# A change to a kernel

A Trainium2 kernel in raw Bass. Each change is traced through the code before it is run; then its result is given, and at the end why.

## The inputs

From the reference program:

~~~python
D_MODEL = 1024
BATCH = 1
SEQ = 512
DEPTH = 2
CHUNK = 64
N_MIXERS = 2
POOL_WINDOWS = (2, 4, 8, 16)
N_POOL_GROUPS = len(POOL_WINDOWS)
POOL_GROUP_DIM = D_MODEL // N_POOL_GROUPS
CONV_WIDTH = 3
D_FF = ((8 * D_MODEL // 3 + 255) // 256) * 256
N_SUB = 3
N_MOD = 3
RMS_EPS = 1e-6
N_POOL_LAYERS = (DEPTH + 1) // 2
N_CONV_LAYERS = DEPTH // 2
DEPTH_2 = 1
D_MIX = D_MODEL
SB_HEADS = 8
SB_HEAD_DIM = 64
D_SB = SB_HEADS * SB_HEAD_DIM
D_RG = D_MIX - D_SB
RG_BLOCKS = 8
RG_BLOCK_DIM = D_RG // RG_BLOCKS
CONV_WIDTH_2 = 4
RG_C = 8.0
D_IN_PROJ = 3 * D_SB + 2 * D_RG
Q_BLOCK = 128
PEER_HEADS = 8
PEER_N_KEYS = 128
PEER_N_EXPERTS = PEER_N_KEYS * PEER_N_KEYS
PEER_D_KEY = 256
PEER_HALF = PEER_D_KEY // 2
PEER_TOPK = 16
TOKEN_CHUNK = 128
EPS = 1e-6
_drawn_inputs = setup_inputs
def setup_inputs(seed=0):
    out = dict(first_inputs(seed))
    for name, value in second_inputs(seed + 1).items():
        if name != "x":
            out[name + "_2"] = value
    return out
def setup_inputs(seed=0):
    import zlib
    import numpy as np
    out = dict(_drawn_inputs(seed))
    spreads = {}
    factors = {'q_norm_2': 5.19,
     'k_norm_2': 5.398,
     'rg_b_a_2': 32.041,
     'rg_b_x_2': 8.0,
     'out_norm_sb_2': 9.241,
     'out_norm_rg_2': 9.088,
     'norm_ffn_2': 9.897}
    for name, (base, spread) in spreads.items():
        noise = np.random.default_rng([zlib.crc32(name.encode()), seed]).standard_normal(out[name].shape)
        drawn = base * np.exp(spread * noise) if base else spread * noise
        out[name] = __import__('jax').numpy.asarray(drawn.astype(out[name].dtype))
    for name, factor in factors.items():
        out[name] = (out[name] * factor).astype(out[name].dtype)
    return out
~~~

## The kernel

This version passes the check below. Parts that the changes do not touch are left out, as marked.

~~~python
import concourse.bass as bass
from concourse import mybir
import numpy as np
F32 = mybir.dt.float32
F32R = mybir.dt.float32r
BF16 = mybir.dt.bfloat16
U32 = mybir.dt.uint32
ALU = mybir.AluOpType
ACT = mybir.ActivationFunctionType
AXX = mybir.AxisListType.X
P = 128
T = 512
D = 1024
KT = D // P
FF = 2816
FT = FF // P
# ... lines 17 to 30 left out
NORM_TILES = (8, 8, 8, 8, 8, 8, 8, 8, 0, 0, 8)
ALL_NORMS = (0, 1, 2, 3, 4, 5, 6, 7, 10)
SQ_NORMS = (0, 1, 2, 3, 4, 5, 6, 10)
SPLIT_NORMS = (0, 2, 3, 4, 5, 7, 10)
# ... lines 35 to 51 stand in the diff
N_GROUPS = _at
SMALL = {}
_at = 0
for _name, _n in (("ada_b", 18 * KT), ("norm_g", 6 * KT), ("pool_scale", KT),
# ... lines 56 to 61 left out
for _name, _n in (("norm_mix", KT), ("q_gain", 1), ("k_gain", 1), ("conv_w2", 16), ("conv_b2", 4),
                  ("b_a", 4), ("b_x", 4), ("lam", 4), ("out_gain", KT), ("norm_ffn", KT),
                  ("zero2", KT), ("eps2", 1)):
# ... lines 65 to 67 left out
HEADS = 8
# ... lines 69 to 72 left out
CT = 4
N_PLAIN = 5
BLK, MASK, MEAN_H, IDENT, IOTA = range(N_PLAIN)
TRI, ONES, IDENT_R, FAR = range(4)
AB_COLS = 768
AB_OFF = {1: (0, 384), 3: (384, 512), 2: (512, 768)}
PH = 8
HP = 2 * PH
NK = 128
TOP = 16
# ... lines 83 to 103 left out
UNITS = []
for _h in range(0, HEADS, 2):
    UNITS += [("outer", ((_h, 1, 0), (_h, 3, 384))), ("outer", ((_h + 1, 1, 0), (_h + 1, 3, 384))),
              ("middle", ((_h, 2, 0), (_h + 1, 2, 256))),
# ... lines 108 to 114 stand in the diff
    return c if i is None else i * m + c
def tiles_before(norms, n):
    return sum(NORM_TILES[m] for m in norms if m < n)
def scaled_before(n):
    return KT * XS_NORMS.index(n)
def build(nc, stream, ada, c_rows, smalls, consts, bands_in, smalls2, consts2, keys, u_rows, xin, out):
    KB = 1024
    def place(name, kib, shape, dt):
        return nc.alloc_sbuf_tensor_at(name, shape, dt, offset=base + int(kib * KB))
# ... lines 124 to 161 left out
    gain_sq = place("gain_sq", 98.28125, [P, KT], F32)
    sqsum_g = place("sqsum_g", 123.5, [P, T], F32)
    final_std = place("final_std", 200, [P, T], F32)
    shifts = place("shifts", 98.875, [P, KT, 2], F32R)
# ... lines 166 to 171 stand in the diff
    q_scaled = place("q_scaled", 196, [P, 2, T], F32)
    bands_raw = place("bands_raw", 88, [P, 4, 2 * BAND], F32)
    bands = place("bands", 187.5, [P, 4, 2 * BAND], F32R)
    wide_hi = place("wide_hi", 195.5, [P, KT, P], F32R)
# ... lines 176 to 186 left out
    q_hi = place("q_hi", 100, [P, CT, T], F32R)
    q_lo = place("q_lo", 108, [P, CT, T], F32R)
    k_hi = place("k_hi", 116, [P, CT, T], F32R)
    k_lo = place("k_lo", 124, [P, CT, T], F32R)
# ... lines 191 to 208 left out
    ab_hi = [place(f"ab_hi{a}", at_kb, [P, 2, AB_COLS], F32R) for a, at_kb in enumerate((80, 88))]
    ab_hi_first = place("ab_hi_first", 148, [P, 2, AB_COLS], F32R)
    ab_lo = [place(f"ab_lo{a}", at_kb, [P, 2, AB_COLS], F32R) for a, at_kb in enumerate((168, 174))]
# ... lines 212 to 219 left out
    sq_plain = place("sq_plain", 203.25, [P, N_PLAIN, P], F32)
# ... lines 221 to 262 left out
    we = [place(f"we{s}", at_kb, [P, 2, TD], F32R) for s, at_kb in enumerate((190, 193, 196, 164))]
# ... lines 264 to 269 left out
    psum = [nc.alloc_psum_tensor(f"bank{b}", [P, T], F32) for b in range(8)]
    sems = {}
    def sem(name):
        if name not in sems:
            sems[name] = nc.alloc_semaphore(name)
        return sems[name]
# ... lines 276 to 278 left out
    lo_ready = sem("lo_ready")
# ... lines 280 to 288 left out
    shift_hi_ready = sem("shift_hi_ready")
    shifts_ready = sem("shifts_ready")
    shift_turned = sem("shift_turned")
    pair_scaled = sem("pair_scaled")
# ... lines 293 to 298 stand in the diff
    hhi_ready = sem("hhi_ready")
    h_ready = sem("h_ready")
    silu_ready = sem("silu_ready")
    u_mul = sem("u_mul")
# ... lines 303 to 349 left out
    gelu_ready = sem("gelu_ready")
    rg_done = sem("rg_done")
    vhi_ready = sem("vhi_ready")
    v_ready = sem("v_ready")
    v_done = sem("v_done")
    z_ready = sem("z_ready")
# ... lines 356 to 361 left out
    w32_ready = sem("w32_ready")
    w_ready = sem("w_ready")
    pv_done = sem("pv_done")
    o_ready = sem("o_ready")
# ... lines 366 to 406 left out
    def S2(name, k=0, n=1):
        return small2[:, SMALL2[name] + k:SMALL2[name] + k + n]
# ... lines 409 to 429 left out
    with nc.Block() as block:
        @block.sync
        def _(sp):
            sp.dma_start(small[:, :], smalls).then_inc(const_landed, 16)
            sp.dma_start(mean_d[:, :], consts[:, 0:P]).then_inc(const_landed, 16)
            def load(c, i, m):
                s = c % R
                if c >= R:
                    sp.wait_ge(lo_ready, at(c - R + 1, i, m))
# ... lines 439 to 458 left out
        def _(pool):
            def lo(c, i, m):
                s = c % R
                pool.wait_ge(hi_ready, at(c + 1, i, m))
                pool.tensor_tensor(wlo[:, s, :, :], raw[:, s, :, :], whi[:, s, :, :].bitcast(F32),
                                   ALU.subtract).then_inc(lo_ready, 1)
# ... lines 465 to 474 left out
            pool.wait_ge(rstd_ready, ALL_NORMS.index(7) + 1)
# ... lines 476 to 500 left out
        def _(act):
            def hi(c, i=None, m=0):
# ... lines 503 to 508 left out
                act.activation(whi[:, s, :, :], raw[:, s, :, :], ACT.Copy).then_inc(hi_ready, 1)
# ... lines 510 to 515 left out
            def square(n, k, src=x, t0=0):
# ... lines 517 to 523 left out
                act.activation(sq[:, k % 2, :], src[:, t0 + k, :], ACT.Square).then_inc(sq_ready, 1)
            def scaled_high(n, k):
# ... lines 526 to 530 left out
                act.activation(xs_hi[n][:, k, :], x[:, k, :], ACT.Copy, scale=scale_of(n, k)).then_inc(xs_hi_ready, 1)
            def norm(n, h_out, src=x, t0=0, squared=0, ahead=None):
# ... lines 533 to 536 left out
                act.wait_ge(ms_ready if n else sq_used, ALL_NORMS.index(n) if n else KT)
                act.activation(std[:, :], psum[7][:, :], ACT.Sqrt, bias=S("eps") if n < 7 else S2("eps2")).then_inc(std_ready, 1)
# ... lines 539 to 544 left out
            def h_high(n, k):
                act.activation(hhi[:, k, :], plain(n)[:, k, :], ACT.Identity, bias=shift_of(n, k)).then_inc(hhi_ready, 1)
            def ffn(q):
                g0 = SEG[f"ffn{q}_in"][0]
                it0 = ADA_AT.get(q)
                def tile(j, i, units=False):
# ... lines 551 to 558 left out
                    if q and t == FT * q:
                        act.wait_ge(pair_scaled, 2 * DEFERRED.index(SUB_NORM[q]) + 1)
                        act.activation(silu[:, 0, :], u32[:, 1, :], ACT.Silu, bias=turned_shift[:, 0:1]).then_inc(silu_ready, 1)
# ... lines 562 to 564 left out
                    act.activation(uhi[:, j, :] if i is None else uhi[:, bass.ds(i * BODY + j, 1), :].rearrange("p a t -> p (a t)"), u32[:, j % 2, :], ACT.Copy).then_inc(uhi_ready, 1)
# ... lines 566 to 575 left out
                if q == 3:
                    act.wait_ge(mod_ready, 18)
                    act.dma_start(small2[:, :], smalls2).then_inc(const2_landed, 16)
                    act.dma_start(sq_plain[:, :, :], consts2[:, 0:N_PLAIN, :]).then_inc(const2_landed, 16)
                    act.dma_start(round_raw[:, :], consts2[:, N_PLAIN:, :].rearrange("p a n -> p (a n)")).then_inc(const2_landed, 16)
                    act.wait_ge(const2_landed, 48)
                    act.activation(sq_round[:, :, :].rearrange("p a n -> p (a n)"), round_raw[:, :], ACT.Copy).then_inc(const2_ready, 1)
# ... lines 583 to 585 left out
                for half in range(2):
                    c = g1 + half * (FT // 2) + LOOK
                    hi(c)
                    if q == 0:
# ... lines 590 to 593 left out
                        else:
                            act.wait_ge(const_landed, 64)
                            act.wait_ge(u_ready, FT)
                            act.activation(bands[:, :, :], bands_raw[:, :, :], ACT.Copy).then_inc(bands_hi, 1)
# ... lines 598 to 620 left out
            for half in range(2):
                act.activation(wide_out[:, half * T:(half + 1) * T], psum[6 + half][:, :], ACT.Copy).then_inc(wide_copied, 1)
            act.wait_ge(ms_ready, ALL_NORMS.index(1))
            act.activation(tok_std[:, :], psum[3][:, 0:2 * TT], ACT.Sqrt, bias=S("eps")).then_inc(std_ready, 1)
            hi(SEG["pool"][0] + LOOK)
            for half in range(2):
                for tt in range(TT):
                    act.wait_ge(pool_z, TT * half + tt + 1)
                    act.activation(z_hi[:, tt, half * T:(half + 1) * T], z32[:, tt, :], ACT.Copy).then_inc(pool_hi, 1)
# ... lines 630 to 637 left out
            def conv_tile(j, i):
# ... lines 639 to 644 left out
                if j == 0:
                    act.wait_ge(pair_scaled, 2 * DEFERRED.index(4) + 1)
                    act.activation(cgate[:, 0, :], cv[:, 1, :], ACT.Identity, bias=turned_shift[:, 0:1]).then_inc(cgate_ready, 1)
                else:
                    act.activation(cgate[:, j % 2, :], psum[3 * (j % 2)][:, :], ACT.Copy).then_inc(cgate_ready, 1)
# ... lines 650 to 652 left out
                act.activation(yhi[:, j, :], y32[:, j % 2, :], ACT.Copy).then_inc(yhi_ready, 1)
# ... lines 654 to 666 left out
            act.wait_ge(ms_ready, ALL_NORMS.index(7))
            act.activation(std[:, :], psum[6][:, :], ACT.Sqrt, bias=S("eps_sq")).then_inc(std_ready, 1)
            act.activation(final_std[:, :], psum[7][:, :], ACT.Sqrt, bias=S("eps")).then_inc(std_ready, 1)
# ... lines 670 to 674 left out
            def q_std(t):
# ... lines 676 to 678 left out
                act.activation(qstd[:, :], psum[6 + t % 2][:, :], ACT.Sqrt, bias=S2("eps2")).then_inc(qstd_ready, 1)
            def q_round(t):
                act.wait_ge(qn_ready, t + 1)
                dst = q_hi if t < CT else k_hi
                act.activation(dst[:, t % CT, :], qn[:, t % 2, :], ACT.Copy).then_inc(qhi_ready, 1)
            def round_xc(c):
                act.wait_ge(xc_ready, c + 1)
                act.activation(xc_hi[:, c, :], xc[:, c, :], ACT.Copy).then_inc(xc_hi_ready, 1)
            for t in range(2 * CT):
# ... lines 688 to 691 left out
                else:
                    act.wait_ge(pair_scaled, 2 * DEFERRED.index(7) + t + 1)
                act.activation(qsq[:, t % 2, :], psum[QK_BANK[t]][:, :] if t >= 2 else q_scaled[:, t, :], ACT.Square).then_inc(qsq_ready, 1)
# ... lines 695 to 700 left out
            for c in range(CT):
# ... lines 702 to 709 left out
                act.activation(xpad[:, c % 2, 8:8 + T], psum[XR_BANK[c]][:, :], ACT.Copy).then_inc(xpad_ready, 1)
# ... lines 711 to 719 left out
            def sigmoids(c):
# ... lines 721 to 725 left out
                act.activation(r_gate[:, c, :], psum[b][:, :], ACT.Sigmoid, bias=S2("b_a", c)).then_inc(gates_ready, 1)
                act.activation(i_gate[:, c, :], psum[b + 1][:, :], ACT.Sigmoid, bias=S2("b_x", c)).then_inc(gates_ready, 1)
# ... lines 728 to 738 left out
            for c in range(CT):
                act.wait_ge(a_ready, c + 1)
                act.activation(r_gate[:, c, :], a_dec[:, c, :], ACT.Square).then_inc(a_ready, 1)
            hi(v0 + 2)
            for c in range(CT):
                act.wait_ge(rg_neg, c + 1)
                act.activation(r_gate[:, c, :], tanh_a[:, c, :], ACT.Sqrt, scale=-1.0).then_inc(rg_root, 1)
            hi(v0 + 3)
            for c in range(CT):
                act.wait_ge(pe_groups, gr_group(c) + 1)
                act.activation(gelu_out[:, c, :], psum[GR_BANK[c]][:, :], ACT.Gelu_apprx_tanh).then_inc(gelu_ready, 1)
            act.wait_ge(q_ready, 2 * CT)
            def round_values(st):
                if st < CT - 1:
                    act.wait_ge(v_done, st + 1)
                else:
                    act.wait_ge(pe_groups, v0 + CT)
                act.activation(v_hi[:, st, :], psum[V_BANK[st]][:, :], ACT.Copy).then_inc(vhi_ready, 1)
            act.preload_act_table_set("natural_log_exp_and_others")
            steps = [0]
            def weights(u):
# ... lines 760 to 762 left out
                act.activation(w32[:, u % 2, :], psum[Z_BANK[u % ZN]][:, :], ACT.Exp).then_inc(w32_ready, 1)
            def square_out(j):
                k = OUT_ORDER[j]
                if k < CT:
# ... lines 767 to 779 stand in the diff
                if u >= 2:
                    act.wait_ge(l_ready, u - 1)
                for src, func, kw in ((psum[Z_BANK[u % ZN]][:, :], ACT.Abs, {}), (sp[:, u % 2, :], ACT.Exp, {"scale": -1.0}),
                                      (sp[:, u % 2, :], ACT.Ln, {"bias": one_col[:, :]})):
                    act.activation(sp[:, u % 2, :], src, func, **kw).then_inc(lnx_step, 1)
                    steps[0] += 1
                    if func == ACT.Abs and u >= LAG:
# ... lines 787 to 805 stand in the diff
            for c in range(KT):
                if c:
                    hi(g0 + c + LOOK)
                    square(10, c - 1)
# ... lines 810 to 813 left out
            for t in range(HP):
# ... lines 815 to 818 left out
                if t >= 2:
# ... lines 820 to 822 left out
                    act.activation(qt32[:, t % 2, :], psum[QUERY_BANK[t % 4]][:, :], ACT.Copy).then_inc(query_copied, 1)
                if t == 1:
                    act.wait_ge(h_turned, 1)
                    for half in range(2):
                        act.activation(h_row[:, half * T:(half + 1) * T], psum[6 + half][:, :], ACT.Copy).then_inc(h_row_ready, 1)
# ... lines 828 to 841 left out
            def columns_run(m0, n):
                if m0 == 0:
                    for m in range(4):
                        column(m, None)
                    m0, n = 4, n - 4
                with act.Fori(0, n // 4) as i:
                    for m in range(m0, m0 + 4):
                        column(m, i)
            def weigh(c):
# ... lines 851 to 854 left out
                for k in range(TC):
                    ins = act.activation(hot_w[:, s, k, :], hot_m[:, s, k, :], ACT.Copy, scale=pick_w[:, TC * c + k:TC * c + k + 1])
                ins.then_inc(weights_ready, 1)
            def take_rows(c):
                act.wait_ge(hot_used, c + 1)
                for half in range(2):
                    k = TC * (c % CHUNKS) + 4 * half
                    act.activation(spread[:, :, k:k + 4],
                                   psum[2 * (c % 2) + half][:, :].rearrange("p (m t) -> p m t", t=4), ACT.Copy).then_inc(spread_ready, 1)
# ... lines 864 to 869 left out
            for j in range(DT):
# ... lines 871 to 882 left out
                for k in range(GAPS[j] - 4 * (j == DT - 1)):
                    for p in (2 * k, 2 * k + 1):
                        if j < DT - 1 and p < PIECES:
                            rows = slice(PIECE * p, PIECE * p + PIECE)
# ... lines 887 to 902 left out
            def out_step(m, i=None):
# ... lines 904 to 910 left out
                act.activation(we[m % WSLOTS][:, 0, :], we32[:, m % 2, :], ACT.Copy).then_inc(we_hi_ready, 1)
# ... lines 912 to 931 left out
            for half in range(2):
                act.activation(y[:, 0, half * T:(half + 1) * T], psum[half][:, :], ACT.Copy).then_inc(y0_ready, 1)
# ... lines 934 to 938 left out
            for tt in range(1, TT):
                act.wait_ge(y_sums, tt)
                act.activation(y[:, tt, T:D], psum[2 * tt + 1][:, :], ACT.Copy).then_inc(y_right, 1)
        @block.vector
        def _(dve):
# ... lines 944 to 950 left out
            def ada_finish(it, i=None, m=0):
                dve.wait_ge(ada_used, at(KT * (it + 1), i, KT * m))
                cols = mod[:, it * KT:(it + 1) * KT] if i is None else mod[:, bass.ds(i * KT + it * KT, KT)]
                bias = S("ada_b", it * KT, KT) if i is None else small[:, bass.ds(i * KT + (SMALL["ada_b"] + it * KT), KT)]
                dve.tensor_tensor(cols, ada_dot[:, :], bias, ALU.add).then_inc(mod_ready, 1)
# ... lines 956 to 984 left out
            def inverse_root(n):
                dve.wait_ge(std_ready, ALL_NORMS.index(n) + 1)
                dve.reciprocal(rstd[:, :], std[:, :]).then_inc(rstd_ready, 1)
                dve.wait_ge(rstd_ready, ALL_NORMS.index(n) + 1)
            def split_shift(n):
                shift = mod[:, 3 * n * KT:(3 * n + 1) * KT]
                dve.tensor_copy(shifts[:, :, 0], shift).then_inc(shift_hi_ready, 1)
                dve.wait_ge(shift_hi_ready, DEFERRED.index(n) + 1)
# ... lines 993 to 997 left out
            def scale_pair(n, to, banks, groups):
                dve.wait_ge(pe_groups, groups)
                if n < 6:
                    halves = psum[6][:, 0:4].rearrange("p (g a) -> p a g", a=2)
                    dve.tensor_copy(turned_shift[:, :], halves[:, 1, :]).then_inc(shift_turned, 1)
                    dve.wait_ge(shift_turned, 2 * DEFERRED.index(n) + 1)
                    dve.tensor_tensor(turned_shift[:, :], turned_shift[:, :], halves[:, 0, :], ALU.add).then_inc(shift_turned, 1)
                    dve.wait_ge(shift_turned, 2 * DEFERRED.index(n) + 2)
# ... lines 1006 to 1045 left out
            def ffn(q):
# ... lines 1047 to 1049 left out
                def tile(j, i):
                    g = g0 + 2 * j
                    t = FT * q + j
                    if q and t == FT * q:
                        dve.wait_ge(uhi_ready, t)
                        scale_pair(n, (u32[:, 1, :], u32[:, 0, :]), (4, 5), g + 2)
                        dve.wait_ge(pair_scaled, 2 * DEFERRED.index(n) + 2)
# ... lines 1057 to 1161 left out
            dve.wait_ge(std_ready, ALL_NORMS.index(1) + 1)
            dve.reciprocal(tok_rstd[:, :], tok_std[:, :]).then_inc(rstd_ready, 1)
            dve.wait_ge(rstd_ready, ALL_NORMS.index(1) + 1)
# ... lines 1165 to 1198 left out
            dve.wait_ge(pair_scaled, 2 * DEFERRED.index(4) + 2)
# ... lines 1200 to 1233 left out
            dve.wait_ge(std_ready, ALL_NORMS.index(6) + 1)
            dve.reciprocal(rstd[:, :], std[:, :]).then_inc(rstd_ready, 1)
            dve.wait_ge(rstd_ready, ALL_NORMS.index(6) + 1)
            norm_rest(7, rooted=True)
            scale_pair(7, (q_scaled[:, 0, :], q_scaled[:, 1, :]), (4, 5), SEG["qk"][0] + 2)
            dve.wait_ge(pair_scaled, 2 * DEFERRED.index(7) + 2)
            dve.wait_ge(std_ready, ALL_NORMS.index(7) + 1)
            dve.reciprocal(final_std[:, :], final_std[:, :]).then_inc(rstd_ready, 1)
            dve.memset(xpad[:, :, 0:8], 0.0).then_inc(setup_done, 1)
            def q_low(t):
                dve.wait_ge(qhi_ready, t + 1)
                a, b = (q_hi, q_lo) if t < CT else (k_hi, k_lo)
                dve.tensor_tensor(b[:, t % CT, :], qn[:, t % 2, :], a[:, t % CT, :].bitcast(F32), ALU.subtract).then_inc(q_ready, 1)
            for t in range(2 * CT):
# ... lines 1248 to 1254 left out
                gain = dk(5)[:, 0:1] if t < CT else S2("k_gain")
# ... lines 1256 to 1265 left out
            for c in range(CT):
                dve.wait_ge(xpad_ready, c + 1)
                row = xpad[:, c % 2, :]
                xchained(dve.tensor_scalar(cx[:, 0, :], row[:, 8:8 + T], S2("conv_w2", 3 * CT + c), S2("conv_b2", c), ALU.mult, ALU.add))
                xchained(dve.scalar_tensor_tensor(cx[:, 1, :], row[:, 7:7 + T], S2("conv_w2", 2 * CT + c), cx[:, 0, :], ALU.mult, ALU.add))
                xchained(dve.scalar_tensor_tensor(cx[:, 0, :], row[:, 6:6 + T], S2("conv_w2", CT + c), cx[:, 1, :], ALU.mult, ALU.add))
                dve.scalar_tensor_tensor(xc[:, c, :], row[:, 5:5 + T], S2("conv_w2", c), cx[:, 0, :], ALU.mult, ALU.add).then_inc(xc_ready, 1)
# ... lines 1273 to 1286 left out
            def rg_times_gelu(c):
                dve.wait_ge(gelu_ready, c + 1)
                dve.wait_ge(rg_done, c + 1)
                dve.tensor_tensor(o[:, CT + c, :], o[:, CT + c, :], gelu_out[:, c, :], ALU.mult).then_inc(rg_out, 1)
            def values_low(st):
                dve.wait_ge(rg_done, st + 1)
                dve.wait_ge(vhi_ready, st + 1)
                dve.tensor_tensor(v_lo[:, st, :], psum[V_BANK[st]][:, :], v_hi[:, st, :].bitcast(F32), ALU.subtract).then_inc(v_ready, 1)
            def take_o(h):
# ... lines 1296 to 1301 stand in the diff
                    dve.wait_ge(pv_done, u - 1)
# ... lines 1303 to 1316 stand in the diff
                    hi, lo = (z[:, h % 2, 0:T] for z in (highs_of(h), ab_lo[a]))
                elif kind == "middle":
                    buf = buf.rearrange("p (a n) -> p a n", a=2)
                    hi, lo = (z[:, :, T:AB_COLS] for z in (highs_of(h), ab_lo[a]))
                else:
                    hi, lo = (z[:, h % 2, :] for z in (whole_hi, whole_lo))
                if kind == "whole":
                    if h >= 2:
                        dve.wait_ge(expo_ready, LAST_OF_HEAD[h - 2] + 1)
                elif h >= 4:
                    dve.wait_ge(expo_ready, LAST_OF_HEAD[h // 2 * 2 - 3] + 1)
# ... lines 1328 to 1333 left out
                if u in OUT_LOW_AT:
                    c = SEG["mix_out"][0] + OUT_LOW_AT[u]
                    dve.wait_ge(hi_ready, c + 1)
                    dve.tensor_tensor(wlo[:, c % R, :, :], raw[:, c % R, :, :], whi[:, c % R, :, :].bitcast(F32),
                                      ALU.subtract).then_inc(lo_ready, 1)
            def out_low(j):
                k = OUT_ORDER[j]
                dve.wait_ge(xs_hi_ready, scaled_before(8) + j + 1)
# ... lines 1342 to 1351 stand in the diff
            out_low(KT - 1)
            for r, half in enumerate((1, 0)):
                dve.wait_ge(out_std_ready, r + 1)
                dve.reciprocal(out_rstd[half][:, :], out_std[:, half, :]).then_inc(mix_step, 1)
            dve.wait_ge(mix_step, 2)
            g0 = SEG["mix_out"][0]
            for g in range(KT):
                sb, rg = psum[SB_BANK[g % 4]][:, :], psum[RG_BANK[g % 4]][:, :]
# ... lines 1360 to 1377 left out
            dve.wait_ge(pair_scaled, 2 * (DEFERRED.index(10) - 1) + 2)
            dve.tensor_copy(iota_b[:, :], sq_plain[:, IOTA, :]).then_inc(iota_ready, 1)
# ... lines 1380 to 1419 left out
            for z, (a0, a1, n) in enumerate(PAIRS):
                sel(dve.tensor_scalar(row_at[:, a0:a1], iota_b[:, a0:a1], float(n), float(PAIR_AT[z] - a0 * n), ALU.mult, ALU.add))
            up = SEG["up"][0]
            def lo(c, i=None, m=0):
                s = c % R
                dve.wait_ge(hi_ready, at(c + 1, i, m))
                dve.tensor_tensor(wlo[:, s, :, :], raw[:, s, :, :], whi[:, s, :, :].bitcast(F32), ALU.subtract).then_inc(lo_ready, 1)
# ... lines 1427 to 1442 left out
            def take_turned(j):
                cols = slice(j * P, (j + 1) * P)
# ... lines 1445 to 1447 left out
            def best_pairs(tt):
# ... lines 1449 to 1480 left out
                for half in range(2):
                    marks, values = (iota_b[:, 0:TOP], top_b[:, :, 1, tt, :]) if half else (row_at[:, :], row_step[:, :, tt, :])
# ... lines 1483 to 1511 left out
            dve.wait_ge(lo_ready, up + LOOK + LEAD_AT[TT])
# ... lines 1513 to 1581 left out
        def _(pe):
# ... lines 1583 to 1586 left out
            def row_group(bank, c, i=None, m=0, hi=None, lo=None, first=None, ready=h_ready):
                hi = hhi if hi is None else hi
                lo = hlo if lo is None else lo
                pe.wait_ge(lo_ready, at(c + 1, i, m))
# ... lines 1591 to 1595 left out
            def first_pair(banks, c, first):
                pe.wait_ge(lo_ready, c + 2)
# ... lines 1598 to 1612 left out
            def deferred_pair(n, banks, c):
# ... lines 1614 to 1619 left out
                pe.wait_ge(lo_ready, c + 2)
                pe.wait_ge(x_ready, KT * (min(n, 8) - 1 - (n == 7)) + (7 if n in (5, 10) else 4))
                if shifted:
                    pe.wait_ge(shifts_ready, DEFERRED.index(n) + 1)
# ... lines 1624 to 1646 left out
            def ffn(q, h_first):
# ... lines 1648 to 1667 left out
                def out_group(half, f, i):
                    c = g1 + half * (FT // 2) + f
                    pe.wait_ge(lo_ready, at(c + 1, i, 4))
                    pe.wait_ge(u_ready, at(FT * q + 2 * f + 2, i, 8))
                    last = i is None and f == FT // 2 - 1
# ... lines 1673 to 1713 left out
            pe.wait_ge(lo_ready, pool0 + 2)
# ... lines 1715 to 1720 left out
            for half in range(2):
                pe.wait_ge(xs_hi_ready, scaled_before(1) + 4 * half + 4)
                pe.wait_ge(xs_ready, scaled_before(1) + 4 * half + 4)
                for tt in range(TT):
                    if half == 0 and tt == 2:
                        pe.wait_ge(wide_copied, 2)
                        pe.wait_ge(sq_used, tiles_before(SQ_NORMS, 1) + KT)
                        for m in range(TT):
                            mm = pe.matmul(psum[3][:, 2 * m:2 * m + 2], sqsum[:, P * m:P * m + P], mean_d[:, 0:2], start=True, stop=True,
                                           skip_group_check=True)
                        mm.then_inc(ms_ready, 1)
                    if half and tt == 3:
                        pe.wait_ge(std_ready, ALL_NORMS.index(1) + 1)
# ... lines 1734 to 1737 left out
            for half in range(2):
                pe.wait_ge(pool_ready, TT * half + TT)
                for k in range(4 * half, 4 * half + 4):
                    g, w = k // 2, 2 << (k // 2)
                    out, cols = psum[(k + 4) % KT], slice(P * k, P * k + P)
                    for part in (z_hi, z_lo):
                        first = part is z_hi
                        for tt in range(TT):
                            n = min(BAND, T - P * tt)
                            at_col = 0 if tt == 0 else BAND
                            mm = pe.matmul(out[:, P * tt:P * tt + n], part[:, tt, cols], bands[:, g, at_col:at_col + n],
                                           start=first and tt == 0, stop=not first and tt == TT - 1, skip_group_check=True)
                        if first and g:
                            pe.matmul(out[:, 0:w], z_hi[:, 0, cols], corner_lo[:, CORNER[w]:CORNER[w] + w], start=False, stop=False, skip_group_check=True)
# ... lines 1752 to 1769 left out
            def q_mean(t):
# ... lines 1771 to 1773 left out
                pe.matmul(psum[6 + t % 2][:, :], sq_plain[:, BLK, :], qsq[:, t % 2, :], start=True, stop=True).then_inc(qms_ready, 1)
            deferred_pair(7, psum[4:6], g0)
            first_pair(psum[2:4], g0 + 2, 5 * KT)
            for t in range(4, 2 * CT):
                if t < 6:
                    pe.wait_ge(pair_scaled, 2 * DEFERRED.index(7) + t - 3)
# ... lines 1780 to 1801 left out
            pe.wait_ge(lo_ready, c0 + 1)
# ... lines 1803 to 1807 left out
            gelu_branch(2)
            gelu_branch(3)
            g0 = SEG["v"][0]
            def values(st):
# ... lines 1812 to 1818 stand in the diff
                        pe.wait_ge(lo_ready, g0 + k // 2 + 1)
                    rh, rl = (w[:, s, 4 * a:4 * a + 4, :].rearrange("p b n -> p (b n)") for w in (whi, wlo))
                    pe.matmul(out, hhi[:, k, cols], rh, start=k == 0, stop=False)
                    pe.matmul(out, hlo[:, k, cols], rh, start=False, stop=False)
                    mm = pe.matmul(out, hhi[:, k, cols], rl, start=False, stop=k == KT - 1)
                    if st == CT - 1 and a:
# ... lines 1825 to 1851 stand in the diff
                                   start=False, stop=False, skip_group_check=True)
                return mm
            def softplus(h, j):
                if j == 0:
                    return whole_hi[:, h % 2, :], whole_lo[:, h % 2, :]
                first, last = AB_OFF[j]
                return highs_of(h)[:, h % 2, first:last], ab_lo[h // 2 % 2][:, h % 2, first:last]
            def exponent(u):
                pe.wait_ge(l_ready, lows_for(u))
                for h, i, off in UNITS[u][1]:
                    for j in range(i, CT):
                        out = psum[Z_BANK[u % ZN]][:, off + P * (j - i):off + T - P * i]
                        for part in softplus(h, j):
                            mm = pe.matmul(out, sq_round[:, TRI if j == i else ONES, :], part,
                                           start=False, stop=j == CT - 1, skip_group_check=True)
                mm.then_inc(expo_ready, 1)
            def weighted(u):
                kind, parts = UNITS[u]
# ... lines 1870 to 1875 stand in the diff
                    n = T - P * i
                    out = psum[4 + h % 2][:, P * i:T]
                    fc = slice(P * (h // 2), P * (h // 2) + P)
                    cols = slice(off, off + n)
                    pe.matmul(out, v_hi[:, i, fc], w_hi[:, u % 2, cols], start=kind == "outer" and p == 0, stop=False, skip_group_check=True)
                    pe.matmul(out, v_hi[:, i, fc], w_lo[:, u % 2, cols], start=False, stop=False, skip_group_check=True)
                    mm = pe.matmul(out, v_lo[:, i, fc], w_hi[:, u % 2, cols], start=False, stop=kind == "whole", skip_group_check=True)
                mm.then_inc(pv_done, 1)
# ... lines 1884 to 1894 stand in the diff
                for j in range(CT * half, CT * half + CT):
                    k = OUT_ORDER[j]
                    if g == 0:
                        pe.wait_ge(xs_hi_ready, scaled_before(8) + j + 1)
                    pe.matmul(bank, whi[:, s, k, :], xs_hi[8][:, k, :], start=j % CT == 0, stop=False)
                    pe.matmul(bank, wlo[:, s, k, :], xs_hi[8][:, k, :], start=False, stop=False)
            def out_rest(bank, g, half):
                for j in range(CT * half, CT * half + CT):
                    k = OUT_ORDER[j]
                    if g == 0:
                        pe.wait_ge(xs_ready, scaled_before(8) + j + 1)
                    mm = pe.matmul(bank, whi[:, (m0 + g) % R, k, :], xs_lo[8][:, k, :], start=False, stop=j % CT == CT - 1)
                return mm
            def rg_part(g):
                out_high(psum[RG_BANK[g % 4]][:, :], g, 0)
                out_rest(psum[RG_BANK[g % 4]][:, :], g, 0)
            def sb_part(g):
# ... lines 1912 to 1956 stand in the diff
                    pe.wait_ge(query_copied, t - 1)
                    pe.wait_ge(top_step, 5 * TT * (t - 1))
                else:
                    pe.wait_ge(pair_scaled, 2 * (DEFERRED.index(10) - 1) + t + 1)
                queries = qt32 if t >= 2 else q_scaled
                for tt in range(TT):
                    cols = slice(tt * P, (tt + 1) * P)
# ... lines 1964 to 1971 left out
            for k in range(KT):
                part = psum[6 + k // 4][:, (k % 4) * P:(k % 4 + 1) * P]
                pe.matmul(part, hhi[:, k, 0:P], sq_round[:, IDENT_R, :], start=k % 4 == 0, stop=False, skip_group_check=True)
                mm = pe.matmul(part, hlo[:, k, 0:P], sq_round[:, IDENT_R, :], start=False, stop=k % 4 == 3, skip_group_check=True)
            mm.then_inc(h_turned, 1)
            for t in range(4, HP):
                if t < 6:
                    pe.wait_ge(pair_scaled, 2 * (DEFERRED.index(10) - 1) + t - 3)
# ... lines 1980 to 1984 left out
            def column(m, i):
                if m >= 4:
                    pe.wait_ge(gelu_done, at(m - 3, i, 4))
                elif m == 2:
                    pe.wait_ge(h_row_ready, 2)
                row_group(psum[4 + m % 4][:, 0:TD], up + m, i, 4, hi=hhi[:, :, P:T], lo=hlo[:, :, P:T])
            def columns_run(m0, n):
                if m0 == 0:
# ... lines 1993 to 1996 left out
                    m0, n = 4, n - 4
                with pe.Fori(0, n // 4) as i:
                    for m in range(m0, m0 + 4):
# ... lines 2000 to 2010 left out
            for tt in range(TT):
# ... lines 2012 to 2017 left out
                for part in range(3):
                    mm = pe.matmul(psum[0][:, part * P:(part + 1) * P], chosen[:, part, :], sq_plain[:, IDENT, :], start=True, stop=True)
# ... lines 2020 to 2026 left out
            def turn_x(tt):
                for k in range(KT):
                    mm = pe.matmul(psum[2 * tt + k // 4][:, (k % 4) * P:(k % 4 + 1) * P], x_back[:, k, tt * P:(tt + 1) * P],
                                   sq_plain[:, IDENT, :], start=tt == 0 and k % 4 == 0, stop=tt == 0 and k % 4 == 3, skip_group_check=True)
                if tt == 0:
                    mm.then_inc(x_turned, 1)
            def out_rows(m, i=None):
                c = down + m
                pe.wait_ge(lo_ready, at(c + 1, i, 4))
                pe.wait_ge(we_ready, at(m + 1, i, 4))
                last = m == NK - 1
                for tt in range(1, TT):
                    if m == 0 and tt == 2:
                        pe.wait_ge(gelu_done, NK)
                    toks = slice((tt - 1) * P, tt * P)
                    for half in range(2):
                        rh, rl = (w[:, c % R, 4 * half:4 * half + 4, :].rearrange("p b n -> p (b n)") for w in (whi, wlo))
                        bank = psum[2 * tt + half][:, :]
                        pe.matmul(bank, we[m % WSLOTS][:, 0, toks], rh, start=m == 0, stop=False, skip_group_check=True)
                        pe.matmul(bank, we[m % WSLOTS][:, 1, toks], rh, start=False, stop=False, skip_group_check=True)
                        mm = pe.matmul(bank, we[m % WSLOTS][:, 0, toks], rl, start=False, stop=last, skip_group_check=True)
                    if last:
# ... lines 2049 to 2146 left out
~~~

## The check

Each version is built for the chip and then run in the instruction-level simulator with its race detector on. The run must end, and the outputs must be finite and agree with the reference within bounds. A version can fail by a data race, a semaphore race, a deadlock, NaN or inf, wrong values, a read of memory that it has not written, or a refusal by the build. The simulator fills memory that was never written with NaN and refuses most reads of bytes that still belong to an earlier tile. The race detector takes semaphore waits and drains, with what follows from them, as order. Queue order serves between TensorE's matmuls and transposes, except in the row-tile case below; on another engine it does not order a compute instruction's write after an earlier compute instruction's read, whatever the distance. It also counts as data races, when nothing orders them, two engines on one PSUM bank and 32-partition quadrant, reads included; two matmuls from different row tiles of one tiling mode into one bank and quadrant; and two Pool instructions in which different Q7 cores both read or both write the same 16 partitions, the cores being counted from each operand's start partition. A wait on an engine's compute instruction covers its earlier compute instructions. Most reads of SBUF or PSUM bytes last written under another tensor's name are refused, padding included.

## Change 1, to the kernel above

~~~diff
--- before.py
+++ after.py
@@ -35,17 +35,20 @@
 XS_NORMS = (1, 2, 3, 4, 5, 7, 8, 10)
 DEFERRED = (2, 3, 4, 5, 7, 8, 10)
 OUT_ORDER = (4, 5, 6, 7, 0, 1, 2, 3)
-OUT_AT = {5: 4, 7: 5, 9: 6, 10: 7, 13: 0, 17: 1}
+SQUARE_AT = {2: 0, 3: 1, 4: 2, 5: 3, 11: 4, 16: 5}
+SCALE_AT = {7: 0, 8: 1, 9: 2, 10: 3, 11: 4, 16: 5}
+ADD_AT = 17
 LAG = 4
-Z_BANK = (2, 3, 0, 1, 6)
-V_BANK = (4, 5, 4, 5)
-VALUES_AT = {1: 0, 2: 1, 3: 2, 5: 3}
-OUT_HIGH_AT = {6: 0, 8: 1, 10: 2}
-OUT_LOW_AT = {8: 0, 11: 1, 14: 2}
+Z_BANK = (2, 3, 0, 1, 6, 7)
+V_BANK = (4, 5, 4, 4)
+MEAN_BANK = 5
+HIGH_VALUES_AT = {2: 0, 3: 1, 5: 2, 7: 3}
+LOW_VALUES_AT = {2: 0, 3: 1, 5: 2}
+OUT_HIGH_AT = {9: 0, 11: 1, 13: 2}
+OUT_LOW_AT = {11: 0, 14: 1, 16: 2}
 ZN = len(Z_BANK)
-MEAN_COPY_AT = 13
-RG_BANK = (2, 3, 6, 5)
-SB_BANK = (0, 1, 4, 7)
+RG_BANK = (0, 1, 6, 5)
+SB_BANK = (2, 3, 4, 7)
 DECAY_STEPS = 21
 CORNER = {4: 0, 8: 4, 16: 12}
 BAND = P + 16
@@ -108,7 +111,7 @@
               ("whole", ((_h, 0, 0),)), ("whole", ((_h + 1, 0, 0),))]
 PAIR = 5
 LAST_OF_HEAD = {_h: PAIR * (_h // 2) + 3 + _h % 2 for _h in range(HEADS)}
-TAKE_AT = {LAST_OF_HEAD[_h] + LAG + 2: _h for _h in range(HEADS)}
+TAKE_AT = {PAIR * _t + PAIR + LAG: _t for _t in range(CT)}
 def lows_for(u):
     return PAIR * (u // PAIR) + max(u % PAIR, 2) + 1
 def at(c, i, m):
@@ -166,6 +169,7 @@
     turned_shift = place("turned_shift", 98.5625, [P, 2], F32)
     mean_kept = place("mean_kept", 86, [P, T], F32)
     out_sq = place("out_sq", 200, [P, T], F32)
+    out_sq_next = place("out_sq_next", 94, [P, T], F32)
     out_std = place("out_std", 99.5, [P, 2, T], F32)
     out_rstd = [place("out_rstd0", 200, [P, T], F32), place("out_rstd1", 105.5, [P, T], F32)]
     out_part = place("out_part", 196, [P, 2, T], F32)
@@ -293,6 +297,8 @@
     pool_banks = sem("pool_banks")
     out_sq_ready = sem("out_sq_ready")
     out_sq_used = sem("out_sq_used")
+    out_sq_added = sem("out_sq_added")
+    mean_copied = sem("mean_copied")
     out_std_ready = sem("out_std_ready")
     mix_step = sem("mix_step")
     xn_ready = sem("xn_ready")
@@ -767,13 +773,20 @@
                     act.wait_ge(o_ready, 2 * k + 2)
                 else:
                     act.wait_ge(rg_out, k - CT + 1)
-                if j:
+                if 0 < j <= CT:
                     act.wait_ge(out_sq_used, j)
-                act.activation(out_sq[:, :], o[:, k, :], ACT.Square).then_inc(out_sq_ready, 1)
+                elif j > CT + 1:
+                    act.wait_ge(out_sq_added, j - CT - 1)
+                act.activation(out_sq[:, :] if j <= CT else out_sq_next[:, :], o[:, k, :], ACT.Square).then_inc(out_sq_ready, 1)
+            def scale_out(j):
+                k = OUT_ORDER[j]
                 act.activation(xs_hi[8][:, k, :], o[:, k, :], ACT.Copy, scale=scale_of(8, k)).then_inc(xs_hi_ready, 1)
             for u in range(len(UNITS)):
-                if u in VALUES_AT:
-                    round_values(VALUES_AT[u])
+                if u in HIGH_VALUES_AT:
+                    round_values(HIGH_VALUES_AT[u])
+                    if HIGH_VALUES_AT[u] == CT - 1:
+                        act.wait_ge(out_sq_used, CT)
+                        act.activation(mean_kept[:, :], psum[MEAN_BANK][:, :], ACT.Copy).then_inc(mean_copied, 1)
                 if u in OUT_HIGH_AT:
                     hi(SEG["mix_out"][0] + OUT_HIGH_AT[u])
                 act.wait_ge(z_ready, u + 1)
@@ -787,19 +800,20 @@
                         weights(u - LAG)
                     if func != ACT.Ln:
                         act.wait_ge(lnx_step, steps[0])
-                if u == MEAN_COPY_AT:
-                    act.wait_ge(out_sq_used, CT)
-                    act.activation(mean_kept[:, :], psum[7][:, :], ACT.Copy)
-                if u in OUT_AT:
-                    square_out(OUT_ORDER.index(OUT_AT[u]))
+                if u in SQUARE_AT:
+                    square_out(SQUARE_AT[u])
+                if u in SCALE_AT:
+                    scale_out(SCALE_AT[u])
             for u in range(len(UNITS) - LAG, len(UNITS)):
                 weights(u)
                 if u == len(UNITS) - 3:
                     square_out(KT - 2)
+                    scale_out(KT - 2)
             square_out(KT - 1)
+            scale_out(KT - 1)
             for half in (1, 0):
-                act.wait_ge(out_sq_used, CT if half else KT)
-                act.activation(out_std[:, half, :], mean_kept[:, :] if half else psum[7][:, :], ACT.Sqrt, bias=S2("eps2")).then_inc(out_std_ready, 1)
+                act.wait_ge(out_sq_used, CT if half else CT + 2)
+                act.activation(out_std[:, half, :], mean_kept[:, :] if half else psum[MEAN_BANK][:, :], ACT.Sqrt, bias=S2("eps2")).then_inc(out_std_ready, 1)
             act.dma_start(key32[:, :, :], keys).then_inc(keys_landed, 16)
             hi(SEG["mix_out"][0] + LOOK)
             g0 = SEG["mix_out"][0]
@@ -1296,6 +1310,11 @@
                 dve.wait_ge(pv_done, LAST_OF_HEAD[h] + 1)
                 rows = slice(64 * (h % 2), 64 * (h % 2) + 64)
                 dve.tensor_copy(o[rows, h // 2, :], psum[4 + h % 2][rows, :]).then_inc(o_ready, 1)
+            def add_out_square(n):
+                dve.wait_ge(out_sq_ready, CT + 2 + n)
+                if n > 1:
+                    dve.wait_ge(out_sq_added, n - 1)
+                dve.tensor_tensor(out_sq[:, :], out_sq[:, :], out_sq_next[:, :], ALU.add).then_inc(out_sq_added, 1)
             def round_weights(u):
                 dve.wait_ge(w32_ready, u + 1)
                 if u >= 2:
@@ -1303,14 +1322,19 @@
                 dve.tensor_copy(w_hi[:, u % 2, :], w32[:, u % 2, :]).then_inc(whi_ready, 1)
             for u, (kind, parts) in enumerate(UNITS):
                 buf, h = sp[:, u % 2, :], parts[0][0]
-                if u in VALUES_AT:
-                    values_low(VALUES_AT[u])
-                if u in TAKE_AT:
-                    take_o(TAKE_AT[u])
+                if u in LOW_VALUES_AT:
+                    values_low(LOW_VALUES_AT[u])
                 if u >= LAG:
                     round_weights(u - LAG)
+                if u in TAKE_AT:
+                    take_o(2 * TAKE_AT[u])
+                    take_o(2 * TAKE_AT[u] + 1)
+                if u == ADD_AT:
+                    add_out_square(1)
                 dve.wait_ge(lnx_step, 3 * (u + 1))
                 dve.scalar_tensor_tensor(buf, psum[Z_BANK[u % ZN]][:, :], 0.0, buf, ALU.max, ALU.add).then_inc(sp_ready, 1)
+                if u == PAIR:
+                    values_low(CT - 1)
                 dve.wait_ge(sp_ready, 2 * u + 1)
                 a = h // 2 % 2
                 if kind == "outer":
@@ -1342,10 +1366,13 @@
                 dve.scalar_tensor_tensor(xs_lo[8][:, k, :], o[:, k, :], scale_of(8, k), xs_hi[8][:, k, :].bitcast(F32),
                                          ALU.mult, ALU.subtract).then_inc(xs_ready, 1)
             for u in range(len(UNITS), len(UNITS) + LAG + 3):
-                if u in TAKE_AT:
-                    take_o(TAKE_AT[u])
                 if u < len(UNITS) + LAG:
                     round_weights(u - LAG)
+                if u == len(UNITS) + LAG - 1:
+                    add_out_square(2)
+                if u in TAKE_AT:
+                    take_o(2 * TAKE_AT[u])
+                    take_o(2 * TAKE_AT[u] + 1)
                 for j in {len(UNITS): (0, 1), len(UNITS) + 1: (2, 3), len(UNITS) + 2: (4, 5)}.get(u, ()):
                     out_low(j)
             out_low(KT - 2)
@@ -1812,7 +1839,7 @@
                 cols = slice(st * P, st * P + P)
                 out = psum[V_BANK[st]][:, :]
                 if st >= 2:
-                    pe.wait_ge(v_ready, st - 1)
+                    pe.wait_ge(v_ready, (1, 3)[st - 2])
                 for k in range(KT):
                     s, a = (g0 + k // 2) % R, k % 2
                     if st == 0 and a == 0:
@@ -1825,27 +1852,30 @@
                         mm.then_inc(pe_groups, 1)
                 if st < CT - 1:
                     mm.then_inc(v_done, 1)
-            def scores(u):
+            def scores(*units):
+                u = units[-1]
                 if u >= ZN:
                     pe.wait_ge(w32_ready, u - ZN + 1)
                 elif u >= 2:
-                    pe.wait_ge(gelu_ready, 3 if u == 4 else 2)
-                bank = psum[Z_BANK[u % ZN]]
-                for p, (h, i, off) in enumerate(UNITS[u][1]):
-                    r, t = slice(64 * (h % 2), 64 * (h % 2) + 64), h // 2
-                    out = bank[:, off:off + T - P * i]
-                    kc, qc = slice(P * i, P * i + P), slice(P * i, T)
-                    if p == 1 and UNITS[u][0] == "middle":
+                    pe.wait_ge(gelu_ready, CT if u == 5 else 3 if u == 4 else 2)
+                middle = UNITS[u][0] == "middle"
+                for p in range(len(UNITS[u][1])):
+                    if p == 1 and middle:
                         pe.wait_ge(half_scored, u // PAIR + 1)
-                    pe.matmul(out, k_hi[r, t, kc], q_hi[r, t, qc], start=p == 0, stop=False, skip_group_check=True)
-                    pe.matmul(out, k_hi[r, t, kc], q_lo[r, t, qc], start=False, stop=False, skip_group_check=True)
-                    mm = pe.matmul(out, k_lo[r, t, kc], q_hi[r, t, qc], start=False, stop=False, skip_group_check=True)
-                    if p == 0 and UNITS[u][0] == "middle":
+                    for n, (kz, qz) in enumerate(((k_hi, q_hi), (k_hi, q_lo), (k_lo, q_hi))):
+                        for m in units:
+                            h, i, off = UNITS[m][1][p]
+                            r, t = slice(64 * (h % 2), 64 * (h % 2) + 64), h // 2
+                            mm = pe.matmul(psum[Z_BANK[m % ZN]][:, off:off + T - P * i], kz[r, t, P * i:P * i + P], qz[r, t, P * i:T],
+                                           start=p == 0 and n == 0, stop=False, skip_group_check=True)
+                    if p == 0 and middle:
                         mm.then_inc(half_scored, 1)
-                        far_diagonal(bank, UNITS[u][1])
-                if UNITS[u][0] != "middle":
-                    mm = far_diagonal(bank, UNITS[u][1])
-                mm.then_inc(z_ready, 1)
+                        far_diagonal(psum[Z_BANK[u % ZN]], UNITS[u][1])
+                if middle:
+                    mm.then_inc(z_ready, 1)
+                else:
+                    for m in units:
+                        far_diagonal(psum[Z_BANK[m % ZN]], UNITS[m][1]).then_inc(z_ready, 1)
             def far_diagonal(bank, parts):
                 for _, _, off in parts:
                     mm = pe.matmul(bank[:, off:off + P], sq_round[:, IDENT_R, :], sq_round[:, FAR, :],
@@ -1870,6 +1900,8 @@
                 pe.wait_ge(w_ready, u + 1)
                 if u == 0:
                     pe.wait_ge(v_ready, CT)
+                elif u == 1:
+                    pe.wait_ge(mean_copied, 1)
                 if kind == "outer" and parts[0][0] >= 2:
                     pe.wait_ge(o_ready, parts[0][0] - 1)
                 for p, (h, i, off) in enumerate(parts):
@@ -1884,11 +1916,16 @@
             pe.wait_ge(q_ready, 2 * CT)
             pe.wait_ge(const2_ready, 1)
             pe.wait_ge(gates_ready, 2 * CT)
-            def sum_out(j):
+            def rg_mean(j):
                 pe.wait_ge(out_sq_ready, j + 1)
                 if j == 0:
-                    pe.wait_ge(gelu_ready, CT)
-                pe.matmul(psum[7][:, :], sq_plain[:, MEAN_H, :], out_sq[:, :], start=j % CT == 0, stop=j % CT == CT - 1).then_inc(out_sq_used, 1)
+                    pe.wait_ge(v_ready, 2)
+                pe.matmul(psum[MEAN_BANK][:, :], sq_plain[:, MEAN_H, :], out_sq[:, :], start=j == 0, stop=j == CT - 1).then_inc(out_sq_used, 1)
+            def sb_mean():
+                pe.wait_ge(out_sq_added, 2)
+                pe.matmul(psum[MEAN_BANK][:, :], sq_plain[:, MEAN_H, :], out_sq[:, :], start=True, stop=False).then_inc(out_sq_used, 1)
+                pe.wait_ge(out_sq_ready, KT)
+                pe.matmul(psum[MEAN_BANK][:, :], sq_plain[:, MEAN_H, :], out_sq_next[:, :], start=False, stop=True).then_inc(out_sq_used, 1)
             m0 = SEG["mix_out"][0]
             def out_high(bank, g, half):
                 s = (m0 + g) % R
@@ -1912,45 +1949,78 @@
                 out_high(psum[SB_BANK[g % 4]][:, :], g, 1)
                 out_rest(psum[SB_BANK[g % 4]][:, :], g, 1).then_inc(pe_groups, 1)
             last = len(UNITS)
-            for u in range(CT):
-                scores(u)
-                if u == CT - 1:
-                    exponent(0)
-                    scores(CT)
-                values(u)
-            for u in range(LAG + 1, len(UNITS) + LAG + 1):
-                if u < len(UNITS):
-                    scores(u)
-                if u < len(UNITS) + LAG:
-                    exponent(u - LAG)
-                if u >= LAG + 1:
-                    weighted(u - LAG - 1)
-                if u - 2 in OUT_AT:
-                    sum_out(OUT_ORDER.index(OUT_AT[u - 2]))
-                if u in (last + 1, last + 2):
-                    g = u - last - 1
-                    pe.wait_ge(lo_ready, m0 + g + 1)
-                    pe.wait_ge(w32_ready, last - ZN + g + 1)
-                    out_high(psum[RG_BANK[g]][:, :], g, 0)
-                if u == last + LAG - 1:
-                    for g in range(2):
-                        out_rest(psum[RG_BANK[g]][:, :], g, 0)
-                    sum_out(KT - 2)
+            def rg_high(g):
+                pe.wait_ge(lo_ready, m0 + g + 1)
+                pe.wait_ge(w32_ready, last - ZN + g + 1)
+                out_high(psum[RG_BANK[g]][:, :], g, 0)
+            scores(0, 1)
+            values(0)
+            scores(2)
+            values(1)
+            scores(3, 4)
+            exponent(0)
+            exponent(1)
+            rg_mean(0)
+            values(2)
+            scores(5, 6)
+            rg_mean(1)
+            exponent(2)
+            rg_mean(2)
+            values(3)
+            rg_mean(3)
+            scores(7)
+            exponent(3)
+            weighted(0)
+            weighted(1)
+            exponent(4)
+            weighted(2)
+            scores(8, 9)
+            exponent(5)
+            exponent(6)
+            weighted(3)
+            weighted(4)
+            for t in range(2, CT):
+                u = PAIR * t
+                scores(u, u + 1)
+                exponent(u - 3)
+                exponent(u - 2)
+                scores(u + 2)
+                weighted(u - 5)
+                weighted(u - 4)
+                exponent(u - 1)
+                weighted(u - 3)
+                scores(u + 3, u + 4)
+                exponent(u)
+                exponent(u + 1)
+                weighted(u - 2)
+                weighted(u - 1)
+            exponent(last - 3)
+            exponent(last - 2)
+            rg_high(0)
+            weighted(last - 5)
+            weighted(last - 4)
+            exponent(last - 1)
+            rg_high(1)
+            weighted(last - 3)
+            for g in range(2):
+                out_rest(psum[RG_BANK[g]][:, :], g, 0)
+            weighted(last - 2)
             pe.wait_ge(lo_ready, m0 + 3)
+            out_high(psum[RG_BANK[2]][:, :], 2, 0)
+            weighted(last - 1)
+            out_rest(psum[RG_BANK[2]][:, :], 2, 0)
+            pe.wait_ge(o_ready, HEADS)
+            sb_mean()
             pe.wait_ge(w32_ready, last)
-            rg_part(2)
-            sum_out(KT - 1)
-            sb_part(0)
-            sb_part(1)
-            pe.wait_ge(o_ready, HEADS)
-            sb_part(2)
+            for g in range(3):
+                sb_part(g)
             for g in range(3, KT):
                 pe.wait_ge(lo_ready, m0 + g + 1)
-                if g > 3:
+                if g == 3:
+                    pe.wait_ge(out_std_ready, 2)
+                else:
                     pe.wait_ge(x_ready, 7 * KT + g - 3)
                 rg_part(g)
-                if g == 3:
-                    pe.wait_ge(out_std_ready, 2)
                 sb_part(g)
             def keyed_scores(t):
                 if t >= 2:
~~~

### Trace

1. The hunks in diff order.
- Tables: SQUARE_AT, SCALE_AT and ADD_AT replace OUT_AT. Z_BANK gains bank 7, so ZN=6. V_BANK[3] moves 5→4, and MEAN_BANK=5. The value, high, low, RG and SB tables are rewritten.
- TAKE_AT becomes {9:0, 14:1, 19:2, 24:3}.
- New tensor `out_sq_next` at 94 KiB, 2 KiB.
- New semaphores out_sq_added and mean_copied.
- ScalarE: square_out is split from scale_out, alternates buffers, and the mean_kept copy moves to u=7. Final Sqrt waits change.
- VectorE: add_out_square, values_low(3) inside u=5, paired take_o.
- TensorE: values wait, interleaved scores, mean_copied wait, rg_mean/sb_mean, and an explicit schedule.

2. Constants. UNITS has 4×5=20 entries: outer, outer, middle, whole, whole per pair. CT=4, KT=8, OUT_ORDER=(4,5,6,7,0,1,2,3). PE calls scores for 0,1 / 2 / 3,4 / 5,6 / 7 / 8,9, then t=2 gives 10..14 and t=3 gives 15..19, so z_ready reaches 20. Exponents run 0..6, then 7..11, 12..16, 17, 18, 19. Weighted runs 0..4, 5..9, 10..14, 15..19. Every unit appears once and in order.

3. Space of `out_sq_next`: 94 to 96 KiB. `ab_hi[1]` at 88 takes 2*768*4 = 6144 bytes and ends at 94; `gain_sq` starts at 98.28. No printed neighbour overlaps. Unprinted placements cannot be checked. Its bytes are written whole by the Square with j=5 before any read under that name.

4. Interleaved scores. Heads h and h+1 use rows 0:64 and 64:128, which are different row tiles. Do two of them share a bank and quadrant? Units 0,1 write banks 2,3; 3,4 write 1,6; 5,6 write 7,2; 8,9 write 0,1. Different banks each time. The middle unit shares one bank, and there the second half still has `pe.wait_ge(half_scored, u // PAIR + 1)`. Start is set only for `p == 0 and n == 0`, once per bank, so the part at column 384 finds its bits clear and overwrites, the per-bank rule the Trainium skill gives under PSUM.

5. Bank 7 for unit 5. `CT if u == 5` is never taken, since u is `units[-1]`=6. The wait is then w32_ready 1, set by weights(0) on ScalarE, which was issued after all four Gelu reads; a wait on an engine's compute instruction covers its earlier compute ones. Unit 6 reuses bank 2 of unit 0, covered by the same Exp. scores(8,9) waits 4 (units 2,3); scores(10,11) waits 6 (units 4,5). Closed by those counts.

6. Values and the mean bank. values(2) into bank 4 waits v_ready 1; values(3) into bank 4 waits v_ready 3, after values_low(2). rg_mean(0) into bank 5 waits v_ready 2, after values_low(1) has read it. weighted(0) into bank 4 waits v_ready 4; weighted(1) into bank 5 waits mean_copied. Each new writer has its reader's wait.

7. Does values_low(3), inside VectorE u=5, wait on a ScalarE step that needs VectorE u=5? It waits vhi_ready 4, from ScalarE's top of u=7. ScalarE u=6 needs l_ready 5 (VectorE u=4), z_ready 7 and, by the visible schedule, exponent(2), which needs l_ready 3. The top of u=7 needs values(3), i.e. v_ready 3 from the top of VectorE u=5, and out_sq_used 4. The l_ready 6 wait comes only afterwards. There is no cycle here.

8. Early squares. Squares j=0..3 run at u=2,3,4,5; j waits out_sq_used j. rg_mean(0) precedes values(2); rg_mean(1) follows scores(5,6), which needs w32_ready 1 from ScalarE u=4, before its square. rg_mean(2) sits before values(3), rg_mean(3) after it. These trips advance, given rg_out (its calls are in left-out lines).

9. The pair squares. Counting out_sq_ready, one increment per square_out: u=2→1, 3→2, 4→3, 5→4, u=11 (j=4)→5, u=16 (j=5)→6. The next is j=6, `square_out(KT - 2)`, after the loop, giving 7; j=7 gives 8. Buffers: j=4 goes to out_sq, j=5,6,7 to out_sq_next. The guard for j=6 is
`elif j > CT + 1: act.wait_ge(out_sq_added, j - CT - 1)`, i.e. out_sq_added ≥ 1. For j=7 it is ≥ 2.

10. The adder. `add_out_square(1)` at VectorE u=17 runs `dve.wait_ge(out_sq_ready, CT + 2 + n)` = 4+2+1 = 7. The data it needs, j=4 and j=5, is complete at 6. The seventh increment is square_out(6), which itself waits out_sq_added ≥ 1, the increment of this very add. Could some other instruction supply the seventh? rg_mean(j) waits j+1 and sb_mean waits KT=8 on the same semaphore, consistent with a count from zero and exactly eight squares; no printed line adds another.

11. Is the stop reached regardless of that guard? VectorE is held at u=17 before its `lnx_step` wait, so l_ready stays at 17 (units 0..16). ScalarE passes u=18 with l_ready 17 at most, then u=19 demands `act.wait_ge(l_ready, u - 1)` = 18, which never comes. square_out(6) lies after the loop, so ScalarE cannot even reach it. So two separate loops close: the add waits for a square that follows u=19, and that square waits for the add. TensorE then stays in exponent(15), whose lows_for(15)=18.

12. Does everything before u=17 let VectorE arrive there? take_o(0),(1) at u=9 need pv_done 5; weighted(4) needs w_ready 5, from round_weights(4) at u=8, so it is satisfied. take at u=14 needs pv_done 10; weighted(9) needs round_weights(9) at u=13, good. square_out(4) at u=11 needs o_ready 2 from u=9; square_out(5) at u=16 needs o_ready 4 from u=14. VectorE reaches u=17.

13. The later add(2) would wait 8, the increment of square_out(7), which waits out_sq_added 2: the same shape again. sb_mean and the two Sqrt waits (CT, CT+2=6) are otherwise in line with out_sq_used 4+2.

14. Weighing: banks, row tiles and value buffers are covered by printed waits. The count in add_out_square is one too high and closes a cycle on every schedule, since VectorE, ScalarE and TensorE all stop around unit 17. Unprinted placements (xs_hi[8], the region at 94 KiB) are the remaining uncertainty, but rank below a certain stop. The forecast is a deadlock.

Verdict before the run: it deadlocks (chance of passing: 3 in 100).

### Result

The version deadlocked.

~~~text
DeadlockException: Deadlock detected!
simulate(): machine quiescent with 49 timeline(s) still parked — deadlock:
  core 0 I-17718: parked on SemWait { wait: SyncWait { sync_type: semaphore, id: 197, ant_name: Some("l_ready"), wait_mode: sem_ge_imm, wait_value: Some(18), wait_reg: None }, receive_overhead_ns: 29 }
  core 0 I-17737
~~~

## Trying a fix

Steps 10 and 11 found it. The message's `l_ready` wait for 18 is the count both exponent(15) on TensorE and unit 19 on ScalarE demand; the cut text does not say whose. A repair can lower `CT + 2 + n` by one, which also cures step 13's add(2).

~~~diff
--- before.py
+++ after.py
@@ -1312,5 +1312,5 @@
                 dve.tensor_copy(o[rows, h // 2, :], psum[4 + h % 2][rows, :]).then_inc(o_ready, 1)
             def add_out_square(n):
-                dve.wait_ge(out_sq_ready, CT + 2 + n)
+                dve.wait_ge(out_sq_ready, CT + 1 + n)
                 if n > 1:
                     dve.wait_ge(out_sq_added, n - 1)
~~~

The adds now wait for 6 and 7, the counts that squares j=5 and j=6 bring. The first is reached at ScalarE unit 16, before unit 19 needs `l_ready` 18; the second follows the first add. Square j=7 still waits for the second add, so no buffer is rewritten early. The remaining risk is the tail, which the stop hid, and the unprinted neighbours of `out_sq_next` and `mean_kept`; the printed waits of the tail agree, so a pass is likely. Chance of passing: 82 in 100.

The patched version passed the check.

The run confirms the count: with waits for 6 and 7 the stop is gone and the tail that it hid passes too; the patched version was not run on a chip. The patch cures the fault. Each add still follows the squares it reads, and nothing of the change is given up. No second printed place needs mending, since the one line serves both adds.

## Why change 1 failed

The rule is the code's own count: a wait that a producer depends on must not count that producer. The squares that the two adds need are complete at 6 and 7 increments of `out_sq_ready`.

Before the change, `sum_out(j)` waited for `j + 1`, its own square, and square j + 1 waited for the `out_sq_used` increment that followed, so no wait counted a later square.

A chip would be harmed too: these are semaphore waits in the program that nothing can meet, so the kernel would hang (not run on a chip).

The trace in hindsight. Steps 9 to 11 decided it, and they hold; step 13 rightly found the same off-by-one in the second add. In step 1 the word `alternates` is wrong, since j=0 to 4 go to `out_sq` and j=5, 6 and 7 to `out_sq_next`, as step 9 says for j=4 onwards.

Step 8 rested on left-out `rg_out` calls, step 11 on the left-out lines that raise `l_ready`, step 12 on those that raise `w_ready` (`round_weights` itself raises `whi_ready`), and step 3 on unprinted placements. The `l_ready` wait in the message fits VectorE having got as far as step 12 says. The patched version carries the same banks, value buffers and `out_sq_next` at 94 KiB and passes, so those doubts are settled for the simulator.

To carry over. When a change puts a consumer between producers that one semaphore counts, number the increments that exist before each consumer, and check that its wait count does not include a producer which waits, directly or through other engines, for that consumer.
